# A change to a kernel

A Trainium2 kernel in raw Bass. Each change is traced through the code before it is run; then its result is given, and at the end why.

## The inputs

From the reference program:

~~~python
D_MODEL = 1024
BATCH = 1
SEQ = 512
DEPTH = 1
DEC_BATCH = 8
DEC_SEQ = 1
PAST_LEN = 256
PAGE_SIZE = 128
MIX_WIDTH = D_MODEL
SB_WIDTH = MIX_WIDTH // 2
SSM_WIDTH = MIX_WIDTH - SB_WIDTH
SB_HEAD_DIM = 64
SB_HEADS = SB_WIDTH // SB_HEAD_DIM
SB_BIAS_LO = -7.0
SB_BIAS_HI = -4.0
SSM_GROUP = 16
SSM_GROUPS = SSM_WIDTH // SSM_GROUP
SSM_STATE = 64
IN_WIDTH = 3 * SB_WIDTH + SSM_WIDTH
MEM_TOKENS = 256
MEM_HEADS = 4
MEM_HEAD_DIM = D_MODEL // MEM_HEADS
D_FF = ((8 * D_MODEL // 3 + 127) // 128) * 128
CONV_W = 3
BLOCK_Q = 128
EPS = 1e-6
DT_MIN = 1e-3
DT_MAX = 1e-1
kernel_name = "hymba_s5_stickbreaking_memxattn_convffn_step"
~~~

The reference program's inputs, by name, type and shape:

~~~text
x_prompt: float32 [1, 512, 1024]
x_sample: float32 [8, 1, 1024]
cache_sb_k: float32 [1, 20, 128, 8, 64]
cache_sb_v: float32 [1, 20, 128, 8, 64]
page_table: int32 [8, 2]
state_ssm_re: float32 [1, 8, 32, 64]
state_ssm_im: float32 [1, 8, 32, 64]
state_conv: float32 [1, 8, 2, 2816]
cache_mem_k: float32 [1, 8, 256, 4, 256]
cache_mem_v: float32 [1, 8, 256, 4, 256]
mem_prompt: float32 [1, 256, 1024]
g_mix: float32 [1, 1024]
w_in: float32 [1, 1024, 2048]
sb_bias: float32 [1, 8]
lam_re: float32 [1, 32, 64]
lam_im: float32 [1, 32, 64]
log_dt: float32 [1, 32]
b_re: float32 [1, 32, 64, 16]
b_im: float32 [1, 32, 64, 16]
c_re: float32 [1, 32, 16, 64]
c_im: float32 [1, 32, 16, 64]
d_skip: float32 [1, 512]
w_glu: float32 [1, 512, 512]
b_glu: float32 [1, 512]
g_sb_out: float32 [1, 512]
g_ssm_out: float32 [1, 512]
w_out: float32 [1, 1024, 1024]
g_mem_q: float32 [1, 1024]
g_mem_kv: float32 [1, 1024]
w_mq: float32 [1, 1024, 1024]
w_mk: float32 [1, 1024, 1024]
w_mv: float32 [1, 1024, 1024]
w_mo: float32 [1, 1024, 1024]
g_ffn: float32 [1, 1024]
w_gate: float32 [1, 1024, 2816]
w_up: float32 [1, 1024, 2816]
conv_w: float32 [1, 3, 2816]
conv_b: float32 [1, 2816]
w_down: float32 [1, 2816, 1024]
g_final: float32 [1024]
~~~

## The kernel

This version passes the check below. Parts that the changes do not touch are left out, as marked.

~~~python
from contextlib import ExitStack, contextmanager
import numpy as np
import concourse.bass as bass
from concourse import mybir
F32 = mybir.dt.float32
F32R = mybir.dt.float32r
I32 = mybir.dt.int32
ALU = mybir.AluOpType
ACT = mybir.ActivationFunctionType
AX = mybir.AxisListType
P = 128
D = 1024
KT = D // P
TP = 512
NS = 8
T = TP + NS
HALF = T // 2
EPS = 1e-6
SBW = 512
AT = SBW // P
HEADS = 8
DH = 64
PAGES = 2
PAIRS = 16
GP = 32
CH = 4
NCH = TP // CH
MT = 256
MH = 4
LANE = 32
FF = 2816
FT = FF // P
DOWN_CHUNKS = (8, 8, 6)
N_U, N_Q, N_K, N_V, N_GLU, N_MK, N_MV, N_OUT, N_MQ, N_MO, N_GU, N_DOWN, N_END = (
# ... lines 35 to 39 left out
COL = {}
# ... lines 41 to 44 left out
NCOL = _at
TWO_PI_INV = float(np.float32(1.0 / (2.0 * np.pi)))
ROUND = 12582912.0
TWO_PI_A = 6.28125
TWO_PI_B = 0.0019350051879882812
TWO_PI_C = float(2.0 * np.pi - 6.28125 - 0.0019350051879882812)
HALF_PI = float(np.pi / 2)
PI_IN = 3.1415925
class Order:
    def __init__(self, eng, sem):
        self.eng, self.sem, self.count = eng, sem, 0
    def done(self, ins):
        ins.then_inc(self.sem, 1)
        self.count = self.count + 1
        self.eng.wait_ge(self.sem, self.count)
    @contextmanager
    def loop(self, turns, per_turn):
        start = self.count
        with self.eng.Fori(0, turns) as i:
            self.count = i * per_turn + start
            yield i
        self.count = start + turns * per_turn
def build(nc, xT, memT, wblk, cols_d, bc_d, dskip_d, consts_d, pages_d, kpool, vpool, kmem, vmem,
          conv_prev_rows,
          y_out, k_out, v_out, vs_out, ssm_out_d, gate_out, conv_s0_out, mk_out, mv_out):
    ctx = ExitStack()
    s5ctx, midctx, xctx, ffctx, sbctx = (ExitStack() for _ in range(5))
    def sem(name):
        return ctx.enter_context(nc.semaphore(name))
    def sbuf(where, name, shape, dt=F32):
        return where.enter_context(nc.sbuf_tensor(name, shape, dt))
    with ctx:
        w_raw = sbuf(ctx, "w_raw", [P, 4, 1024])
        w_hi = sbuf(ctx, "w_hi", [P, 2, 1024], F32R)
        w_lo = sbuf(ctx, "w_lo", [P, 2, 1024], F32R)
        x = sbuf(ctx, "x", [P, KT, T])
        h_hi = sbuf(ctx, "h_hi", [P, KT, T], F32R)
        h_lo = sbuf(ctx, "h_lo", [P, KT, T], F32R)
        consts = sbuf(ctx, "consts", [P, 4, P])
        ident, ntri, nones, ones = (consts[:, i, :] for i in range(4))
        cols = sbuf(ctx, "cols", [P, NCOL])
        rinv = sbuf(ctx, "rinv", [P, T])
        rinv_col = sbuf(ctx, "rinv_col", [P, 5])
        acc = sbuf(ctx, "acc", [P, T])
        sq = sbuf(ctx, "sq", [P, T])
        cap = sbuf(ctx, "cap", [P, HEADS])
        never = sbuf(ctx, "never", [P, P])
        hmask = sbuf(ctx, "hmask", [P, HEADS])
        sel = sbuf(ctx, "sel", [P, 4, 4])
        page_ids = sbuf(ctx, "page_ids", [1, NS * PAGES], I32)
        ssm_out = sbuf(ctx, "ssm_out", [P, 2, PAIRS, NS + 1])
        qT = sbuf(sbctx, "qT", [P, AT, T])
        kT = sbuf(sbctx, "kT", [P, AT, T])
        vtok = sbuf(sbctx, "vtok", [P, 4, SBW])
        w2re = sbuf(s5ctx, "w2re", [P, PAIRS, P])
        w2im = sbuf(s5ctx, "w2im", [P, PAIRS, P])
        qre = sbuf(s5ctx, "qre", [P, PAIRS, CH, GP])
        qim = sbuf(s5ctx, "qim", [P, PAIRS, CH, GP])
        mt = sbuf(s5ctx, "mt", [P, PAIRS, P])
# ... lines 104 to 113 left out
        s5ctx.close()
        bmat = ere[:, :, :].rearrange("p k c -> p (k c)")[:, 0:1024].rearrange(
            "p (a k g) -> p a k g", a=2, k=PAIRS)
        ncim = ere[:, :, :].rearrange("p k c -> p (k c)")[:, 1024:1536].rearrange("p (k g) -> p k g", k=PAIRS)
        dskip = ere[:, :, :].rearrange("p k c -> p (k c)")[:, 1536:2048].rearrange("p (k g) -> p k g", k=PAIRS)
        wtre = sre[:, 0:PAIRS * P].rearrange("p (k j g) -> p k j g", k=PAIRS, j=CH)
        wtim = sim[:, 0:PAIRS * P].rearrange("p (k j g) -> p k j g", k=PAIRS, j=CH)
        sre3 = sre[:, :].rearrange("p (k c) -> p k c", k=PAIRS)
        sim3 = sim[:, :].rearrange("p (k c) -> p k c", k=PAIRS)
        uT = kT
        vs = w2re[0:NS, 0:4, :].rearrange("p k s -> p (k s)")
        tmp = vtok
        mkT = sbuf(midctx, "mkT", [P, KT, MT])
        mv = sbuf(midctx, "mv", [P, 2, D])
        memx = mv[:, :, :].rearrange("p a (b t) -> p (a b) t", t=MT)
        att = ExitStack()
        sp = sbuf(att, "sp", [P, 2, 1536])
        osb = sbuf(att, "osb", [P, AT, T])
        yT = sbuf(att, "yT", [P, AT, T])
        m_hi = sbuf(att, "m_hi", [P, KT, MT], F32R)
        m_lo = sbuf(att, "m_lo", [P, KT, MT], F32R)
        kpg = sbuf(att, "kpg", [P, 4, SBW])
        vpg = sbuf(att, "vpg", [P, 4, SBW])
        qdz = sbuf(att, "qdz", [P, AT, NS * LANE])
        dq = sbuf(att, "dq", [P, PAGES * P])
        az = sbuf(att, "az", [P, PAGES, NS, LANE])
        dz = sbuf(att, "dz", [P, 4, PAGES * NS * HEADS])
        rinv_m = sbuf(att, "rinv_m", [P, MT])
        att.close()
# ... lines 143 to 163 left out
        pj = ctx.enter_context(nc.psum_tensor("pj", [P, 4, 512], F32))
        aux = ctx.enter_context(nc.psum_tensor("aux", [P, 4, 512], F32))
# ... lines 166 to 168 left out
        consts_loaded = sem("consts_loaded")
# ... lines 170 to 211 left out
        vs_done = sem("vs_done")
        vs_read = sem("vs_read")
        states_done = sem("states_done")
        ssm_out_done = sem("ssm_out_done")
        y_done = sem("y_done")
        gelu_done = sem("gelu_done")
        y_hi_done = sem("y_hi_done")
        y_split = sem("y_split")
        qk_done = sem("qk_done")
        capped = sem("capped")
        soft_log = sem("soft_log")
        soft_done = sem("soft_done")
        never_built = sem("never_built")
        cum_done = sem("cum_done")
        a_exp = sem("a_exp")
        av_done = sem("av_done")
        o_read = sem("o_read")
        qdz_ready = sem("qdz_ready")
        masks_ready = sem("masks_ready")
        dq_copied = sem("dq_copied")
        dq_turned = sem("dq_turned")
        az_cleared = sem("az_cleared")
        dmask_ready = sem("dmask_ready")
        dx_done = sem("dx_done")
        dscore_pg = sem("dscore_pg")
# ... lines 237 to 278 left out
        def col(name, i=0, n=1):
            return cols[:, COL[name] + i:COL[name] + i + n]
        def h0(part, k):
            return col("h0_im" if part else "h0_re", NS * k, NS)
        def halves(ap):
            return ap.rearrange("p (a t) -> p a t", a=2)
        def slot(e):
            return pj[:, 2 * (e % 2):2 * (e % 2) + 2, 0:HALF]
        def raw_count(n, i=0, step=4):
            return 16 * (n // 4 + 1) + i * (16 * step // 4)
        REGION = [(0, 0, 512), (1, 128, 512), (2, 256, 512), (1, 0, 128)]
        sps = [sp[:, 0, :], sp[:, 1, :], mkT[:, :, :].rearrange("p k t -> p (k t)")[:, 0:1536]]
        def at(h, i, q0):
            bank, a, b = REGION[i]
            t = aux if h % 2 == 0 else pj
            return t[:, bank, a + q0 - 128 * i:b]
        def sp_at(h, i, q0):
            bank, a, b = REGION[i]
            return sps[h % 3][:, 512 * bank + a + q0 - 128 * i:512 * bank + b]
        def spans(h):
            t = aux if h % 2 == 0 else pj
            flat = t[:, :, :].rearrange("p b c -> p (b c)")
            return [(flat[:, a:b], sps[h % 3][:, a:b]) for a, b in ((0, 1024), (1280, 1536))]
        def page_of(m):
            c, t, s = m // 8, m // 4 % 2, m % 4
            return PAGES * (4 * c + s) + t
        def value_slot(m):
            return (vpg if m // 4 % 2 == 0 else kpg)[:, m % 4, :]
        def o_bank(pair):
            return (aux if pair % 2 == 0 else pj)[:, 3, :]
        block = ctx.enter_context(nc.Block())
        @block.sync
        def _(sp_eng):
            eng = sp_eng
            def load_block(n):
                if n >= 4:
                    eng.wait_ge(lo_done, n - 3)
                eng.dma_start(w_raw[:, n % 4, :], wblk[n]).then_inc(raw_loaded[n % 4], 16)
            def load_blocks(first, last):
                with eng.Fori(0, (last - first) // 4) as i:
                    for s in range(4):
                        eng.wait_ge(lo_done, first + s - 3 + i * 4)
                        eng.dma_start(w_raw[:, (first + s) % 4, :], wblk[i * 4 + (first + s)]).then_inc(
                            raw_loaded[(first + s) % 4], 16)
# ... lines 323 to 328 left out
            eng.dma_start(dskip[96:128], dskip_d).then_inc(s5_loaded, 16)
            eng.dma_start(consts[:, :, :], consts_d).then_inc(consts_loaded, 16)
            eng.dma_start(page_ids[:, :], pages_d).then_inc(pages_loaded, 16)
            eng.dma_start(conv_s0_out, conv_prev_rows).then_inc(stored, 16)
# ... lines 333 to 341 left out
            eng.wait_ge(pages_loaded, 16)
            def load_page(n, slot_, pool, loaded):
                page = eng.value_load(page_ids[0:1, n:n + 1], min_val=0, max_val=pool.shape[0] - 1)
                eng.dma_start(slot_, pool[bass.ds(page, 1)].rearrange("a p n -> (a p) n")).then_inc(loaded, 16)
            def load_keys(n):
                load_page(n, kpg[:, n % 4, :], kpool, kpg_loaded[n % 4])
            def load_values(m):
                n = page_of(m)
                load_page(n, value_slot(m), vpool, vpg_loaded[m % 8])
# ... lines 351 to 374 left out
            def load_kmem(b):
                eng.dma_start(kmd[:, b % 3, :], kmem[b]).then_inc(kmd_loaded[b % 3], 16)
            def load_vmem(b):
                eng.dma_start(vmd[:, b % 2, :], vmem[b]).then_inc(vmd_loaded[b % 2], 16)
# ... lines 379 to 396 left out
            eng.wait_ge(stored, 16 * 13)
        @block.gpsimd
        def _(pool):
            order = Order(pool, pool_order)
            def low(n, i=0):
                pool.wait_ge(hi_done, n + 1 + i * 4)
                nc.gpsimd.tensor_tensor(w_lo[:, n % 2, :], w_raw[:, n % 4, :], w_hi[:, n % 2, :].bitcast(F32),
                                        ALU.subtract).then_inc(lo_done, 1)
            nc.gpsimd.memset(u_first[:, :, :], 0.0)
            nc.gpsimd.memset(u_last[:, :, :], 0.0).then_inc(u_zeroed, 1)
            nc.gpsimd.memset(mt[:, :, :], 0.0).then_inc(mt_zeroed, 1)
            order.done(nc.gpsimd.memset(never[:, :], 0.0))
            nc.gpsimd.affine_select(out=never[:, :], in_=never[:, :], compare_op=ALU.is_gt, fill=-1e30, base=0,
                                    pattern=[[1, P]], channel_multiplier=-1).then_inc(never_built, 1)
            low(0)
            low(1)
            low(2)
            pool.wait_ge(powers_done, 1)
            pool.wait_ge(s5_loaded, 48)
            for i in range(CH):
                lre = sm[:, 2 * i, :].unsqueeze(2).broadcast_to([P, PAIRS, GP])
                lim = sm[:, 2 * i + 1, :].unsqueeze(2).broadcast_to([P, PAIRS, GP])
                cre, cim = cmat[:, 0], cmat[:, 1]
                qr, qi = qre[:, :, i, :], qim[:, :, i, :]
                t = q_tmp[:, :, :]
                nc.gpsimd.tensor_tensor(qr, cre, lre, ALU.mult)
                order.done(nc.gpsimd.tensor_tensor(t, cim, lim, ALU.mult))
                order.done(nc.gpsimd.tensor_tensor(qr, qr, t, ALU.subtract))
                low(3 + 3 * i)
                nc.gpsimd.tensor_tensor(qi, cim, lre, ALU.mult)
                order.done(nc.gpsimd.tensor_tensor(t, cre, lim, ALU.mult))
                order.done(nc.gpsimd.tensor_tensor(qi, qi, t, ALU.add))
                low(4 + 3 * i)
                nc.gpsimd.tensor_scalar(qi, qi, -1.0, 0.0, ALU.mult, ALU.add).then_inc(q_built, 1)
                low(5 + 3 * i)
            for n in range(15, 18):
                low(n)
            with pool.Fori(0, (N_END - N_MK) // 4) as i:
                for s in range(4):
                    low(N_MK + s, i)
        @block.tensor
        def _(pe):
            def three(parts, first, last):
                for out, s_hi, s_lo, m_hi_, m_lo_ in parts:
                    pe.matmul(out, s_hi, m_hi_, start=first, stop=False)
                    pe.matmul(out, s_hi, m_lo_, start=False, stop=False)
                    ins = pe.matmul(out, s_lo, m_hi_, start=False, stop=last)
                return ins
            def wide_three(out, stationary, moving, first, last):
                pe.matmul(out, stationary[0], moving[0], start=first, stop=False, skip_group_check=True)
                pe.matmul(out, stationary[0], moving[1], start=False, stop=False, skip_group_check=True)
                return pe.matmul(out, stationary[1], moving[0], start=False, stop=last, skip_group_check=True)
            def weight(n, kt, width=P):
                return (w_hi[:, n % 2, kt * width:(kt + 1) * width], w_lo[:, n % 2, kt * width:(kt + 1) * width])
            def ready(n, e, i=0):
                pe.wait_ge(lo_done, n + 1 + i * 4)
                if e >= 2:
                    pe.wait_ge(evacuated, e - 1 + i * 4)
            def project(n, e, i=0, split_from=None):
                ready(n, e, i)
                for kt in range(KT):
                    if split_from is not None:
                        pe.wait_ge(h_split, split_from + kt + 1)
                    hi, lo = weight(n, kt)
                    ins = three([(slot(e)[:, a, :], hi, lo, halves(h_hi[:, kt, :])[:, a, :],
                                  halves(h_lo[:, kt, :])[:, a, :]) for a in range(2)], kt == 0, kt == KT - 1)
                ins.then_inc(block_done, 1)
            def feature_sums(bank, widths):
                at_ = 0
                for b, w in enumerate(widths):
                    ins = pe.matmul(aux[:, bank + b, 0:w], ones, acc[:, at_:at_ + w], start=True, stop=True)
                    at_ += w
                return ins
            project(0, 0, split_from=0)
            pe.wait_ge(consts_loaded, 16)
            pe.wait_ge(acc_added, 8)
            feature_sums(0, (HALF, HALF))
            for i in range(4):
                pe.matmul(aux[:, 2, i:i + 1], acc[:, P * i:P * (i + 1)], ones[:, 0:1], start=True, stop=True)
            ins = pe.matmul(aux[0:NS, 2, 4:5], acc[:, TP:T], ones[:, 0:1], start=True, stop=True)
            ins.then_inc(stats_done, 1)
            for n in range(1, 4):
                project(n, n)
            pe.wait_ge(wt_built, 1)
            pe.wait_ge(root_done, 1)
            for g in range(8):
                b, wt = g // 2, (wtre, wtim)[g % 2]
                if g >= 4:
                    pe.wait_ge(w2_copied, g - 3)
                for r in range(4):
                    ins = pe.transpose(aux[:, g % 4, P * r:P * (r + 1)],
                                       wt[:, 4 * b + r].rearrange("p j g -> p (j g)"), ident)
                ins.then_inc(wt_turned, 1)
            pe.wait_ge(w2_copied, 5)
            pe.wait_ge(negc_done, 1)
            for k in range(PAIRS):
                out = aux[:, 0, GP * k:GP * (k + 1)]
                pe.matmul(out, wtre[:, k].rearrange("p j g -> p (j g)"), cmat[:, 0, k, :], start=True, stop=False)
                ins = pe.matmul(out, wtim[:, k].rearrange("p j g -> p (j g)"), ncim[:, k, :], start=False, stop=True)
            ins.then_inc(kernel_done, 1)
            def chunk_states(b):
# ... lines 498 to 502 left out
                if b >= 2:
                    pe.wait_ge(v_read, b - 1)
                for part, w2 in enumerate((w2re, w2im)):
                    for r in range(4):
                        k = 4 * b + r
# ... lines 508 to 542 left out
            def group(q):
                return slice(GP * q, GP * (q + 1))
# ... lines 545 to 556 left out
            for a in range(4):
                for term in range(3):
                    for q in range(4):
# ... lines 560 to 562 left out
                        ins = pe.matmul(pj[group(q), 0, NS * a:NS * (a + 1)], stationary, moving,
                                        start=(a == 0 and term == 0), stop=(a == 3 and term == 2),
                                        skip_group_check=True)
            ins.then_inc(y_done, 1)
            def scores(h):
                pair, r0 = h // 2, DH * (h % 2)
                if h == 0:
                    pe.wait_ge(gelu_done, 1)
                    pe.wait_ge(evacuated, 16)
                if h >= 2:
                    pe.wait_ge(a_exp, h - 1)
                for i in range(4):
                    pe.matmul(at(h, i, P * i), kT[r0:r0 + DH, pair, P * i:P * (i + 1)],
                              qT[r0:r0 + DH, pair, P * i:TP], start=(i < 3), stop=False,
                              skip_group_check=True)
                for i in range(4):
                    ins = pe.matmul(at(h, i, P * i)[:, 0:P], ident, never[:, :], start=False, stop=(i == 3),
                                    skip_group_check=True)
                ins.then_inc(qk_done, 1)
            def cumulate(h):
                pe.wait_ge(soft_done, h + 1)
                for i in range(4):
                    for j in range(i, 4):
                        ins = pe.matmul(at(h, i, P * j), ntri if i == j else nones, sp_at(h, j, P * j),
                                        start=False, stop=(j == 3), skip_group_check=True)
                ins.then_inc(cum_done, 1)
            def values(h):
                pair, r0 = h // 2, DH * (h % 2)
                pe.wait_ge(a_exp, h + 1)
                if h % 2 == 0 and pair >= 2:
                    pe.wait_ge(o_read, pair - 1)
                for i in range(4):
                    ins = pe.matmul(o_bank(pair)[r0:r0 + DH, P * i:TP], vtok[:, i, DH * h:DH * (h + 1)],
                                    sp_at(h, i, P * i), start=(i == 0), stop=(i == 3), skip_group_check=True)
                ins.then_inc(av_done, 1)
            def dcol(t, b, pair):
                at_ = (t * NS + b) * HEADS + 2 * pair
                return slice(at_, at_ + 2)
            def decode_scores(n):
                b, t = n // PAGES, n % PAGES
                pe.wait_ge(kpg_loaded[n % 4], 16 * (n // 4 + 1))
                for pair in range(AT):
                    at_ = LANE * b + 14 - 2 * b
                    ins = pe.matmul(aux[LANE * pair:LANE * (pair + 1), 0, P * t:P * (t + 1)],
                                    qdz[:, pair, at_:at_ + LANE], kpg[:, n % 4, P * pair:P * (pair + 1)],
                                    start=(n == 0), stop=(n == NS * PAGES - 1), skip_group_check=True)
                ins.then_inc(dscore_pg, 1)
            def decode_values(g):
                c, t = divmod(g, 2)
                for s in range(4):
                    m = 4 * g + s
                    pe.wait_ge(vpg_loaded[m % 8], 16 * (m // 8 + 1))
                for s in range(4):
                    flat = az[:, t].rearrange("p b w -> p (b w)")
                    at_ = LANE * (4 * c + s) + 8 - 8 * c
                    ins = pe.matmul(aux[LANE * s:LANE * (s + 1), 1, :], flat[:, at_:at_ + LANE],
                                    value_slot(4 * g + s), start=(g == 0), stop=(g == 3), skip_group_check=True)
                ins.then_inc(dav_pg, 1)
            pe.wait_ge(never_built, 1)
            scores(0)
            scores(1)
# ... lines 624 to 631 left out
            for g in range(2):
                pe.wait_ge(lo_done, N_GLU + g + 1)
                for j in range(2):
# ... lines 635 to 637 left out
                    if e == N_GLU:
                        pe.wait_ge(acc_added, 12)
                        pe.matmul(aux[:, 2, 0:MT], ones, acc[:, 0:MT], start=True, stop=False)
                        pe.matmul(aux[:, 2, 0:MT], ones, acc[:, MT:2 * MT], start=False, stop=True).then_inc(
                            stats_done, 1)
                    pe.wait_ge(evacuated, e - 1)
# ... lines 644 to 658 left out
            def memory_keys(m):
                n, e = N_MK + m, N_MK + 2 + m
                ready(n, e)
                for kt in range(KT):
                    hi, lo = weight(n, kt)
                    ins = three([(slot(e)[:, 0, 0:MT], hi, lo, m_hi[:, kt, :], m_lo[:, kt, :])],
                                kt == 0, kt == KT - 1)
                ins.then_inc(block_done, 1)
# ... lines 667 to 670 left out
            W = NS * HEADS
            for t, ones_ in ((0, ntri), (1, nones)):
                pe.matmul(aux[:, 0, 2 * P:2 * P + W], ones_, dz[:, 1, W * t:W * (t + 1)], start=(t == 0), stop=(t == 1))
            pe.matmul(aux[:, 0, 2 * P + W:2 * P + 2 * W], ntri, dz[:, 1, W:2 * W], start=True, stop=True).then_inc(
                dcum_done, 1)
            memory_keys(2)
# ... lines 677 to 699 left out
            with pe.Fori(0, 2) as i:
                for s in range(4):
                    n = N_MV + s
                    pe.wait_ge(lo_done, n + 1 + i * 4)
                    if s % 2 == 0:
                        pe.wait_ge(evacuated, i * 4 + (N_MV + 2) if s == 2 else i * 3 + (N_MV + 1))
                    pair, part = divmod(s, 2)
                    for tt in range(2):
# ... lines 708 to 723 left out
            def mem_scores(h):
                if h == 0:
                    pe.wait_ge(evacuated, N_MO + 2)
                    pe.wait_ge(root_done, 5)
                if h >= 2:
                    pe.wait_ge(p_exp, 4 * (h - 1))
                for qt in range(4):
                    for dd in range(2):
                        ins = pe.matmul(aux[:, 2 * (h % 2) + qt // 2, MT * (qt % 2):MT * (qt % 2 + 1)],
                                        qm[:, 2 * h + dd, P * qt:P * (qt + 1)], mkT[:, 2 * h + dd, :],
                                        start=(dd == 0), stop=(dd == 1))
                ins.then_inc(s_done, 1)
            def lane(h):
                return slice(LANE * h, LANE * (h + 1))
            def window(f, b):
                at_ = LANE * b + NS - 1 - b
                return qz[f // 4][:, f % 4, at_:at_ + LANE]
            def decode_keys(b):
                pe.wait_ge(kmd_loaded[b % 3], 16 * (b // 3 + 1))
                for dd in range(2):
                    for h in range(MH):
                        f = 2 * h + dd
                        ins = pe.matmul(pj[lane(h), 3, 0:MT], window(f, b), kmd[:, b % 3, MT * f:MT * (f + 1)],
                                        start=(b == 0 and dd == 0), stop=(b == NS - 1 and dd == 1),
                                        skip_group_check=True)
                ins.then_inc(kmd_used, 1)
            def memory_decode_values(b):
                pe.wait_ge(vmd_loaded[b % 2], 16 * (b // 2 + 1))
                for t in range(2):
                    flat = pz[:, t].rearrange("p c w -> p (c w)")
                    for h in range(MH):
                        at_ = LANE * (MH * b + h) + NS - 1 - b
                        ins = pe.matmul(pj[lane(h), 1, 0:MT], flat[:, at_:at_ + LANE],
                                        vmd[:, b % 2, D * t + MT * h:D * t + MT * (h + 1)],
                                        start=(b == 0 and t == 0), stop=(b == NS - 1 and t == 1),
                                        skip_group_check=True)
                ins.then_inc(vmd_used, 1)
# ... lines 761 to 825 left out
        def _(act):
            order = Order(act, act_order)
            def high(n, i=0, step=4):
                act.wait_ge(raw_loaded[n % 4], raw_count(n, i, step))
                if n >= 2:
                    act.wait_ge(block_done, n - 1 + i * step)
                nc.scalar.activation(w_hi[:, n % 2, :], w_raw[:, n % 4, :], ACT.Copy).then_inc(hi_done, 1)
            def square(src, width, j, i=0, per=0):
                if not (isinstance(j, int) and j == 0):
                    act.wait_ge(acc_added, j + i * per)
                nc.scalar.activation(sq[:, 0:width], src, ACT.Square).then_inc(sq_ready, 1)
            def root(group, out, src, features):
                act.wait_ge(stats_done, group + 1)
                nc.scalar.activation(out, src, ACT.Sqrt, scale=1.0 / features, bias=eps_col).then_inc(root_done, 1)
            def split_high(kt, gain):
                nc.scalar.activation(h_hi[:, kt, :], x[:, kt, :], ACT.Copy, scale=col(gain, kt)).then_inc(
                    h_hi_done, 1)
            eps_col = EPS
# ... lines 844 to 905 left out
            for a in range(AT):
                nc.scalar.activation(h_hi[:, AT + a, :], yT[:, a, :], ACT.Copy).then_inc(y_hi_done, 1)
            def soft(h):
                act.wait_ge(capped, h + 1)
                for _, run in spans(h):
                    ins = nc.scalar.activation(run, run, ACT.Exp, bias=col("sb_bias", h))
                order.done(ins)
                for _, run in spans(h):
                    ins = nc.scalar.activation(run, run, ACT.Ln, bias=1.0)
                ins.then_inc(soft_log, 1)
# ... lines 916 to 962 left out
            for s in range(8):
                kt = (AT + s) % KT
                act.wait_ge(mix_scaled, s + 1)
                src = yT if kt >= AT else osb
                nc.scalar.activation(h_hi[:, kt, :], src[:, kt % AT, :], ACT.Copy).then_inc(h_hi_done, 1)
                high(N_MV + 2 + s)
            def residual(base, j0):
                with act.Fori(0, 2) as i:
                    for s in range(4):
                        high(base + 2 + s, i)
                        act.wait_ge(evacuated, base + 3 + s + i * 4)
                        square(x[:, i * 4 + s, :], T, j0 + s, i, 4)
            def next_norm(group, gain, free):
                act.wait_ge(block_done, free)
                for kt in range(KT):
                    split_high(kt, gain)
                    if kt == 1:
                        root(group, halves(rinv[:, :]), sums01, D)
# ... lines 981 to 985 left out
            def mem_exp(h):
                act.wait_ge(smax_done, h + 1)
                if h >= 2:
                    act.wait_ge(pt_done, 2 * (h - 1))
                for qt in range(4):
                    nc.scalar.activation(prob[:, h % 2, qt, :],
                                         aux[:, 2 * (h % 2) + qt // 2, MT * (qt % 2):MT * (qt % 2 + 1)], ACT.Exp,
                                         bias=stat[:, h % 2, 0, qt:qt + 1],
                                         accum_out=stat[:, h % 2, 1, qt:qt + 1]).then_inc(p_exp, 1)
# ... lines 995 to 999 left out
            for h in range(MH):
# ... lines 1001 to 1014 left out
                act.wait_ge(o_done, h + 1)
                nc.scalar.activation(h_hi[:, 2 * h:2 * h + 2, 0:TP], pj[:, 2:4, :], ACT.Copy).then_inc(o_hi, 1)
            act.wait_ge(do_turned, 1)
            do_tiles = pj[:, 0, 0:2 * P].rearrange("p (d h r) -> p h d r", d=2, h=MH)[:, :, :, 0:NS]
# ... lines 1019 to 1047 left out
        def _(dve):
            order = Order(dve, dve_order)
            tt, ts, stt = nc.vector.tensor_tensor, nc.vector.tensor_scalar, nc.vector.scalar_tensor_tensor
            def add_square(j, first, width=T, group=0, i=0, per=0):
                dve.wait_ge(sq_ready, j + 1 + i * per)
                if first:
                    if group:
                        dve.wait_ge(stats_done, group)
                    nc.vector.tensor_copy(acc[:, 0:width], sq[:, 0:width]).then_inc(acc_added, 1)
                else:
                    dve.wait_ge(acc_added, j + i * per)
                    tt(acc[:, 0:width], acc[:, 0:width], sq[:, 0:width], ALU.add).then_inc(acc_added, 1)
            def split_low(kt, gain, at_):
                dve.wait_ge(h_hi_done, at_)
                stt(out=h_lo[:, kt, :], in0=x[:, kt, :], scalar=col(gain, kt), in1=h_hi[:, kt, :].bitcast(F32),
                    op0=ALU.mult, op1=ALU.subtract).then_inc(h_split, 1)
            def invert(group, out=None):
                dve.wait_ge(root_done, group + 1)
                out = rinv[:, :] if out is None else out
                nc.vector.reciprocal(out, out).then_inc(rinv_done, 1)
                dve.wait_ge(rinv_done, group + 1)
            def v(i):
                return sm[:, i, :]
            def cmul(out_re, out_im, a_re, a_im, b_re, b_im, t, signal=None):
                tt(t[0], a_re, b_re, ALU.mult)
                tt(t[1], a_im, b_im, ALU.mult)
                tt(t[2], a_re, b_im, ALU.mult)
                order.done(tt(t[3], a_im, b_re, ALU.mult))
                tt(out_re, t[0], t[1], ALU.subtract)
                ins = tt(out_im, t[2], t[3], ALU.add)
                if signal is None:
                    order.done(ins)
                else:
                    ins.then_inc(signal, 1)
                    dve.wait_ge(signal, 1)
# ... lines 1083 to 1127 left out
            def wide(i):
                return v(i).unsqueeze(2).broadcast_to([P, PAIRS, GP])
# ... lines 1130 to 1176 left out
            def project_read(n):
                dve.wait_ge(block_done, n + 1)
                if n < N_K:
                    stt(out=halves(qT[:, n - N_Q, :]), in0=slot(n), scalar=DH ** -0.5, in1=halves(rinv[:, :]),
                        op0=ALU.mult, op1=ALU.mult).then_inc(evacuated, 1)
                else:
                    tt(halves(kT[:, n - N_K, :]), slot(n), halves(rinv[:, :]), ALU.mult).then_inc(evacuated, 1)
            def pairs_of(e, b):
                return e[:, 4 * b:4 * b + 4, :].rearrange("p k c -> p (k c)")
# ... lines 1186 to 1203 left out
            def turn_back(b):
                er, ei = pairs_of(ere, b), pairs_of(eim, b)
                t = [tmp[:, i, :] for i in range(4)]
                tw = [a.rearrange("p (k c) -> p k c", k=4) for a in t]
                out_re, out_im = (a[:, 4 * b:4 * b + 4, 1:NCH + 1] for a in (sre3, sim3))
                tt(t[0], t[1], er, ALU.mult)
                order.done(tt(t[2], t[3], ei, ALU.mult))
                order.done(tt(out_re, tw[0], tw[2], ALU.subtract))
                tt(t[0], t[1], ei, ALU.mult)
                order.done(tt(t[2], t[3], er, ALU.mult))
                tt(out_im, tw[0], tw[2], ALU.add).then_inc(states_done, 1)
                dve.wait_ge(states_done, b + 1)
# ... lines 1216 to 1227 left out
            cmul(out_re, out_im, h0s[0], h0s[1], lam1[0], lam1[1], t)
            for part, out in enumerate((out_re, out_im)):
                ins = tt(out, out, aux[:, 0, P * part:P * (part + 1)].rearrange("p (k b) -> p k b", b=NS), ALU.add)
            ins.then_inc(vs_read, 1)
            nc.vector.tensor_copy(ssm_out[:, 0, :, NS:NS + 1], sre3[:, :, NCH:NCH + 1]).then_inc(ssm_out_done, 1)
# ... lines 1233 to 1235 left out
                dve.wait_ge(block_done, N_V + 2 * pair + 2)
                if pair == 1:
                    ts(vs, aux[0:NS, 1, :], rinv_col[0:NS, 4:5], None, ALU.mult).then_inc(vtail_read, 1)
                tt(vtok[:, :, 2 * P * pair:2 * P * (pair + 1)],
                   pj[:, 2 * pair:2 * pair + 2, :].rearrange("p b (t c) -> p (b t) c", t=2),
                   rinv_col[:, 0:4].unsqueeze(2).broadcast_to([P, 4, 2 * P]), ALU.mult).then_inc(evacuated, 2)
            dve.wait_ge(y_done, 5)
            nc.vector.memset(az[:, :, :, :], 0.0).then_inc(az_cleared, 1)
            order.done(nc.vector.memset(qdz[:, :, :], 0.0))
            slots = qdz[:, :, :].rearrange("p a (b w) -> p a b w", w=LANE)
            nc.vector.tensor_copy(slots[0:DH, :, :, 14], qT[0:DH, :, TP:T])
            nc.vector.tensor_copy(slots[DH:P, :, :, 15], qT[DH:P, :, TP:T]).then_inc(qdz_ready, 1)
            nc.vector.tensor_reduce(hmask[:, :], ident.rearrange("p (m h) -> p h m", h=HEADS), AX.X, ALU.add)
            nc.vector.tensor_reduce(sel[:, :, :].rearrange("p s c -> p (s c)"), ident.rearrange("p (m h) -> p m h", h=HEADS),
                                    AX.X, ALU.add).then_inc(masks_ready, 1)
            order.done(ts(cap[:, :], col("sb_bias", 0, HEADS), -1.0, 40.0, ALU.mult, ALU.add))
            for a in range(AT):
                dve.wait_ge(y_hi_done, a + 1)
                tt(h_lo[:, AT + a, :], yT[:, a, :], h_hi[:, AT + a, :].bitcast(F32), ALU.subtract).then_inc(
                    y_split, 1)
            def read_pair(pair):
                dve.wait_ge(av_done, 2 * pair + 2)
                nc.vector.tensor_copy(osb[:, pair, 0:TP], o_bank(pair)).then_inc(o_read, 1)
            def cap_scores(h):
                dve.wait_ge(qk_done, h + 1)
                if h == 2:
                    dve.wait_ge(kv_stored, 16 * 3)
                if h >= 3:
                    dve.wait_ge(av_done, h - 2)
                for src, run in spans(h):
                    ins = ts(run, src, cap[:, h:h + 1], None, ALU.min)
                ins.then_inc(capped, 1)
            cap_scores(0)
            cap_scores(1)
            for h in range(HEADS):
                if h >= 2:
                    cap_scores(h)
                dve.wait_ge(soft_log, h + 1)
                for src, run in spans(h):
                    ins = stt(out=run, in0=src, scalar=col("sb_bias", h), in1=run, op0=ALU.add, op1=ALU.max)
                ins.then_inc(soft_done, 1)
                if h >= 3 and h % 2 == 1:
                    read_pair((h - 3) // 2)
                if 2 <= h < 6:
                    add_square(8 + h - 2, h == 2, 2 * MT, 1)
            read_pair(3)
            invert(1, rinv_m[:, :])
            for kt in range(KT):
                stt(out=memx[:, kt, :], in0=memx[:, kt, :], scalar=col("g_mem_kv", kt), in1=rinv_m[:, :],
                    op0=ALU.mult, op1=ALU.mult).then_inc(m_scaled, 1)
            for m in range(AT):
                dve.wait_ge(sig_done, m + 1)
                tt(halves(yT[:, m, :]), slot(m), halves(yT[:, m, :]), ALU.mult).then_inc(evacuated, 1)
            def split_memory(first, last):
                for kt in range(first, last):
                    dve.wait_ge(m_hi_done, kt + 1)
                    tt(m_lo[:, kt, :], memx[:, kt, :], m_hi[:, kt, :].bitcast(F32), ALU.subtract).then_inc(m_split, 1)
            def read_keys(m):
                dve.wait_ge(block_done, N_MK + m + 1)
                nc.vector.tensor_copy(mkT[:, m, :], slot(N_MK + 2 + m)[:, 0, 0:MT]).then_inc(evacuated, 1)
# ... lines 1296 to 1340 left out
            for s in range(8):
# ... lines 1342 to 1349 left out
                src = yT if kt >= AT else osb
                tt(h_lo[:, kt, :], src[:, kt % AT, :], h_hi[:, kt, :].bitcast(F32), ALU.subtract).then_inc(h_split, 1)
            def residual(base, group, j0):
                for s in range(8):
                    dve.wait_ge(block_done, base + s + 1)
                    tt(halves(x[:, s, :]), slot(s), halves(x[:, s, :]), ALU.add).then_inc(evacuated, 1)
                    add_square(j0 + s, s == 0, T, group)
            def next_norm(group, gain, at_):
                split_low(0, gain, at_ + 1)
                split_low(1, gain, at_ + 2)
                invert(group)
                for kt in range(2, KT):
                    split_low(kt, gain, at_ + kt + 1)
# ... lines 1363 to 1379 left out
            def mem_max(h):
                dve.wait_ge(s_done, h + 1)
                if h >= 2:
                    dve.wait_ge(p_ready, h - 1)
                banks = aux[:, 2 * (h % 2):2 * (h % 2) + 2, :].rearrange("p b (q k) -> p (b q) k", q=2)
                nc.vector.tensor_reduce(stat[:, h % 2, 0, :], banks, AX.X, ALU.max, negate=True).then_inc(
                    smax_done, 1)
            def mem_norm(h):
                dve.wait_ge(p_exp, 4 * (h + 1))
                order.done(nc.vector.reciprocal(stat[:, h % 2, 2, :], stat[:, h % 2, 1, :]))
                tt(prob[:, h % 2], prob[:, h % 2],
                   stat[:, h % 2, 2, :].unsqueeze(2).broadcast_to([P, 4, MT]), ALU.mult).then_inc(p_ready, 1)
# ... lines 1392 to 1395 left out
            dve.wait_ge(kmd_used, NS)
            nc.vector.tensor_reduce(dstat[:, 0:1], pj[:, 3, 0:MT], AX.X, ALU.max, negate=True).then_inc(
                drow_max, 1)
            dve.wait_ge(drow_exp, 1)
            order.done(nc.vector.reciprocal(dstat[:, 2:3], dstat[:, 1:2]))
            ts(drow[:, :], drow[:, :], dstat[:, 2:3], None, ALU.mult).then_inc(drow_ready, 1)
            for h in range(MH):
# ... lines 1403 to 1405 left out
                tt(h_lo[:, 2 * h:2 * h + 2, 0:TP], pj[:, 2:4, :], h_hi[:, 2 * h:2 * h + 2, 0:TP].bitcast(F32),
                   ALU.subtract).then_inc(o_lo, 1)
                if h + 2 < MH:
                    mem_norm(h + 2)
            dve.wait_ge(do_hi, 1)
            tt(h_lo[:, :, TP:T].rearrange("p (h d) b -> p h d b", d=2),
               pj[:, 0, 0:2 * P].rearrange("p (d h r) -> p h d r", d=2, h=MH)[:, :, :, 0:NS],
               h_hi[:, :, TP:T].rearrange("p (h d) b -> p h d b", d=2).bitcast(F32),
               ALU.subtract).then_inc(do_lo, 1)
            residual(N_MO, 5, 28)
            next_norm(5, "g_ffn", 24)
            nc.vector.memset(gate[:, :, 0:2], 0.0).then_inc(gate_pads, 1)
            dve.wait_ge(gate_pads, 1)
            with order.loop(FT // 2, 4) as i:
                for c in range(2):
                    def tap(name):
                        return cols[:, bass.ds(i * 2 + (COL[name] + c), 1)]
                    def prev(r):
                        return cols[:, bass.ds(i * (4 * NS) + (COL["conv_prev"] + 2 * NS * c + NS * r), NS)]
# ... lines 1425 to 1440 left out
                    tt(a_lo[:, i * 2 + c, :], conv[:, c, :], a_hi[:, i * 2 + c, :].bitcast(F32),
                       ALU.subtract).then_inc(a_split, 1)
            for m in range(KT):
                e = N_DOWN + 2 + m
# ... lines 1445 to 1451 left out
def kernel(**inputs):
# ... lines 1453 to 1456 left out
    def tiles(m):
        return m.T.reshape(-1, P, m.shape[0]).transpose(1, 0, 2)
    def column_block(w, c, width=P):
        b = w[:, c * width:(c + 1) * width].reshape(-1, P, width).transpose(1, 0, 2).reshape(P, -1)
        return np.pad(b, ((0, 0), (0, 1024 - b.shape[1])))
    w_in = a["w_in"][0]
    def half_blocks(w):
        return [column_block(w[D // 2 * part:D // 2 * (part + 1)], c, 2 * P)
                for c in range(w.shape[1] // (2 * P)) for part in range(2)]
# ... lines 1466 to 1475 left out
    def vector(v):
        return v.reshape(-1, P).T
    def states(m):
        m = m.reshape((PAIRS, 2, 64) + m.shape[2:])
        return np.moveaxis(m, 0, 2).reshape((P, PAIRS) + m.shape[3:])
    conv_w = a["conv_w"][0]
    parts = dict(
        g_mix=vector(a["g_mix"][0]), g_mem_q=vector(a["g_mem_q"][0]), g_mem_kv=vector(a["g_mem_kv"][0]),
        g_ffn=vector(a["g_ffn"][0]), g_final=vector(a["g_final"]), g_sb=vector(a["g_sb_out"][0]),
        g_ssm=vector(a["g_ssm_out"][0]), b_glu=vector(a["b_glu"][0]),
        conv_w0=vector(conv_w[0]), conv_w1=vector(conv_w[1]), conv_w2=vector(conv_w[2]),
        conv_b=vector(a["conv_b"][0]),
# ... lines 1488 to 1502 left out
    consts = np.stack([np.eye(P), -np.tril(np.ones((P, P))), -np.ones((P, P)), np.ones((P, P))], axis=1)
    kc, vc = a["cache_sb_k"][0], a["cache_sb_v"][0]
    km, vm = a["cache_mem_k"][0], a["cache_mem_v"][0]
    data = [
        tiles(np.concatenate([a["x_prompt"][0], a["x_sample"][:, 0]])),
        tiles(a["mem_prompt"][0]),
        np.stack(blocks), cols, bc.reshape(P, 4, PAIRS, GP), dskip, consts.astype(f),
        a["page_table"].reshape(1, -1),
        kc.reshape(-1, P, AT, P).transpose(0, 3, 2, 1).reshape(-1, P, SBW),
# ... lines 1512 to 1520 left out
    for i, m in enumerate(data):
        arrays[f"in_{i}"] = np.ascontiguousarray(m)
        args.append(nc.dram_tensor(f"in_{i}", m.shape, mybir.dt.from_np(m.dtype), kind="ExternalInput").ap())
    for i, shape in enumerate(shapes):
        args.append(nc.dram_tensor(f"out_{i}", shape, F32, kind="ExternalOutput").ap())
# ... lines 1526 to 1528 left out
    def rows(m):
        return m.transpose(2, 1, 0).reshape(m.shape[2], -1)
# ... lines 1531 to 1542 left out
~~~

## The check

Each version is built for the chip and then run in the instruction-level simulator with its race detector on. The run must end, and the outputs must be finite and agree with the reference within bounds. A version can fail by a data race, a semaphore race, a deadlock, NaN or inf, wrong values, a read of memory that it has not written, or a refusal by the build. The simulator fills memory that was never written with NaN and refuses most reads of bytes that still belong to an earlier tile.

## Change 1, to the kernel above

~~~diff
--- before.py
+++ after.py
@@ -80,14 +80,20 @@
         x = sbuf(ctx, "x", [P, KT, T])
         h_hi = sbuf(ctx, "h_hi", [P, KT, T], F32R)
         h_lo = sbuf(ctx, "h_lo", [P, KT, T], F32R)
+        with ExitStack() as under:
+            consts_r = sbuf(under, "consts_r", [P, 3, P], F32R)
         consts = sbuf(ctx, "consts", [P, 4, P])
-        ident, ntri, nones, ones = (consts[:, i, :] for i in range(4))
+        ident_r, ntri_r, nones_r = (consts_r[:, i, :] for i in range(3))
+        ident, ntri, nones = (t.bitcast(F32) for t in (ident_r, ntri_r, nones_r))
+        ones = consts[:, 3, :]
         cols = sbuf(ctx, "cols", [P, NCOL])
         rinv = sbuf(ctx, "rinv", [P, T])
         rinv_col = sbuf(ctx, "rinv_col", [P, 5])
         acc = sbuf(ctx, "acc", [P, T])
         sq = sbuf(ctx, "sq", [P, T])
         cap = sbuf(ctx, "cap", [P, HEADS])
+        with ExitStack() as under:
+            never_r = sbuf(under, "never_r", [P, P], F32R)
         never = sbuf(ctx, "never", [P, P])
         hmask = sbuf(ctx, "hmask", [P, HEADS])
         sel = sbuf(ctx, "sel", [P, 4, 4])
@@ -123,10 +129,14 @@
         uT = kT
         vs = w2re[0:NS, 0:4, :].rearrange("p k s -> p (k s)")
         tmp = vtok
+        with ExitStack() as under:
+            sp_lo2 = sbuf(under, "sp_lo2", [P, 1536], F32R)
         mkT = sbuf(midctx, "mkT", [P, KT, MT])
         mv = sbuf(midctx, "mv", [P, 2, D])
         memx = mv[:, :, :].rearrange("p a (b t) -> p (a b) t", t=MT)
         att = ExitStack()
+        with ExitStack() as under:
+            sp_lo = sbuf(under, "sp_lo", [P, 2, 1536], F32R)
         sp = sbuf(att, "sp", [P, 2, 1536])
         osb = sbuf(att, "osb", [P, AT, T])
         yT = sbuf(att, "yT", [P, AT, T])
@@ -221,6 +231,9 @@
         capped = sem("capped")
         soft_log = sem("soft_log")
         soft_done = sem("soft_done")
+        sp_hi_done = sem("sp_hi_done")
+        sp_split = sem("sp_split")
+        consts_rounded = sem("consts_rounded")
         never_built = sem("never_built")
         cum_done = sem("cum_done")
         a_exp = sem("a_exp")
@@ -295,6 +308,16 @@
         def sp_at(h, i, q0):
             bank, a, b = REGION[i]
             return sps[h % 3][:, 512 * bank + a + q0 - 128 * i:512 * bank + b]
+        def hi_at(h, i, q0):
+            bank, a, b = REGION[i]
+            return sp_hi(h)[:, 512 * bank + a + q0 - 128 * i:512 * bank + b]
+        def lo_at(h, i, q0):
+            bank, a, b = REGION[i]
+            return lo_of(h)[:, 512 * bank + a + q0 - 128 * i:512 * bank + b]
+        def lo_of(h):
+            return (sp_lo[:, 0, :], sp_lo[:, 1, :], sp_lo2[:, :])[h % 3]
+        def sp_hi(h):
+            return (h_hi, h_lo)[h % 2][:, 0:4, :].rearrange("p a t -> p (a t)")[:, 0:1536]
         def spans(h):
             t = aux if h % 2 == 0 else pj
             flat = t[:, :, :].rearrange("p b c -> p (b c)")
@@ -406,8 +429,11 @@
             nc.gpsimd.memset(u_last[:, :, :], 0.0).then_inc(u_zeroed, 1)
             nc.gpsimd.memset(mt[:, :, :], 0.0).then_inc(mt_zeroed, 1)
             order.done(nc.gpsimd.memset(never[:, :], 0.0))
-            nc.gpsimd.affine_select(out=never[:, :], in_=never[:, :], compare_op=ALU.is_gt, fill=-1e30, base=0,
-                                    pattern=[[1, P]], channel_multiplier=-1).then_inc(never_built, 1)
+            order.done(nc.gpsimd.affine_select(out=never[:, :], in_=never[:, :], compare_op=ALU.is_gt, fill=-1e30,
+                                               base=0, pattern=[[1, P]], channel_multiplier=-1))
+            nc.gpsimd.tensor_copy(never_r[:, :], never[:, :]).then_inc(never_built, 1)
+            pool.wait_ge(consts_loaded, 16)
+            nc.gpsimd.tensor_copy(consts_r[:, :, :], consts[:, 0:3, :]).then_inc(consts_rounded, 1)
             low(0)
             low(1)
             low(2)
@@ -478,6 +504,7 @@
             for n in range(1, 4):
                 project(n, n)
             pe.wait_ge(wt_built, 1)
+            pe.wait_ge(consts_rounded, 1)
             pe.wait_ge(root_done, 1)
             for g in range(8):
                 b, wt = g // 2, (wtre, wtim)[g % 2]
@@ -576,15 +603,16 @@
                               qT[r0:r0 + DH, pair, P * i:TP], start=(i < 3), stop=False,
                               skip_group_check=True)
                 for i in range(4):
-                    ins = pe.matmul(at(h, i, P * i)[:, 0:P], ident, never[:, :], start=False, stop=(i == 3),
+                    ins = pe.matmul(at(h, i, P * i)[:, 0:P], ident_r, never_r[:, :], start=False, stop=(i == 3),
                                     skip_group_check=True)
                 ins.then_inc(qk_done, 1)
             def cumulate(h):
-                pe.wait_ge(soft_done, h + 1)
+                pe.wait_ge(sp_split, h + 1)
                 for i in range(4):
                     for j in range(i, 4):
-                        ins = pe.matmul(at(h, i, P * j), ntri if i == j else nones, sp_at(h, j, P * j),
-                                        start=False, stop=(j == 3), skip_group_check=True)
+                        for part in (hi_at(h, j, P * j), lo_at(h, j, P * j)):
+                            ins = pe.matmul(at(h, i, P * j), ntri_r if i == j else nones_r, part,
+                                            start=False, stop=(j == 3), skip_group_check=True)
                 ins.then_inc(cum_done, 1)
             def values(h):
                 pair, r0 = h // 2, DH * (h % 2)
@@ -1245,6 +1273,7 @@
             slots = qdz[:, :, :].rearrange("p a (b w) -> p a b w", w=LANE)
             nc.vector.tensor_copy(slots[0:DH, :, :, 14], qT[0:DH, :, TP:T])
             nc.vector.tensor_copy(slots[DH:P, :, :, 15], qT[DH:P, :, TP:T]).then_inc(qdz_ready, 1)
+            dve.wait_ge(consts_rounded, 1)
             nc.vector.tensor_reduce(hmask[:, :], ident.rearrange("p (m h) -> p h m", h=HEADS), AX.X, ALU.add)
             nc.vector.tensor_reduce(sel[:, :, :].rearrange("p s c -> p (s c)"), ident.rearrange("p (m h) -> p m h", h=HEADS),
                                     AX.X, ALU.add).then_inc(masks_ready, 1)
@@ -1256,6 +1285,8 @@
             def read_pair(pair):
                 dve.wait_ge(av_done, 2 * pair + 2)
                 nc.vector.tensor_copy(osb[:, pair, 0:TP], o_bank(pair)).then_inc(o_read, 1)
+            def parts(h):
+                return [(run, sp_hi(h)[:, a:b], lo_of(h)[:, a:b]) for (a, b), (_, run) in zip(((0, 1024), (1280, 1536)), spans(h))]
             def cap_scores(h):
                 dve.wait_ge(qk_done, h + 1)
                 if h == 2:
@@ -1274,6 +1305,14 @@
                 for src, run in spans(h):
                     ins = stt(out=run, in0=src, scalar=col("sb_bias", h), in1=run, op0=ALU.add, op1=ALU.max)
                 ins.then_inc(soft_done, 1)
+                dve.wait_ge(soft_done, h + 1)
+                for run, hi, _ in parts(h):
+                    ins = nc.vector.tensor_copy(hi, run)
+                ins.then_inc(sp_hi_done, 1)
+                dve.wait_ge(sp_hi_done, h + 1)
+                for run, hi, lo in parts(h):
+                    ins = tt(lo, run, hi.bitcast(F32), ALU.subtract)
+                ins.then_inc(sp_split, 1)
                 if h >= 3 and h % 2 == 1:
                     read_pair((h - 3) // 2)
                 if 2 <= h < 6:
~~~

### Trace

1. The hunks, in order.
- Allocation: `consts_r` [P,3,P] F32R is opened and closed in `under` just before `consts`. `ident`, `ntri`, `nones` become F32 views of `consts_r`; `ones` stays `consts[:, 3, :]`.
- `never_r` [P,P] F32R is opened and closed just before `never`.
- `sp_lo2` [P,1536] F32R is opened and closed before `mkT`; `sp_lo` [P,2,1536] F32R before `sp`.
- New semaphores `sp_hi_done`, `sp_split`, `consts_rounded`.
- Helpers `hi_at`, `lo_at`, `lo_of`, `sp_hi`; the last uses `h_hi` or `h_lo` tiles 0:4, flat columns 0:1536.
- Pool: `never` copied to `never_r` (carries `never_built`); `consts[:, 0:3, :]` copied to `consts_r` after `consts_loaded`.
- PE waits `consts_rounded` before the `wt` transposes.
- `scores` masks with `ident_r`, `never_r`; `cumulate` waits `sp_split` and issues hi and lo matmuls.
- DVE waits `consts_rounded` before `hmask` and `sel`; `parts` added; after `soft_done` it writes `hi`, then `lo`.

2. Addresses. Each `under` tensor is freed before the next allocation, so it is meant to lie under it: `consts_r` (1536 B) under `consts` (2048 B), `never_r` under `never` (512 B), `sp_lo` under `sp` (12288 B), `sp_lo2` (6144 B) under `mkT` (8192 B). Space does not grow. `lo_of(h)` is therefore the same bytes as `sps[h % 3]`, under another name.

3. Pool. `order.done` follows the memset and the `affine_select`, so the copy to `never_r` reads finished data. The copy is exactly in place, element for element. Values 0 and -1e30 still mask after rounding. `consts_r` is written after `pool.wait_ge(consts_loaded, 16)`; 0, 1, -1 round exactly. Sync issues the `consts` DMA before any printed wait on `lo_done` that could depend on `low(0)`; lines 323 to 328 are left out. The copy covers bytes 0:1536 per partition; PE reads `ones` at 1536:2048, which is disjoint. Readers of `ident` on PE come after `pe.wait_ge(consts_rounded, 1)`, those on DVE after the new DVE wait. The mask matmul follows `pe.wait_ge(never_built, 1)`. All of these are ordered.

4. DVE split, semaphores. For h = 0: `soft_done` reaches 1, DVE waits 1, copies, `sp_hi_done` 1, waits 1, subtracts, `sp_split` 1; PE waits `sp_split >= 1`. For h = 7 all counts are 8. One increment per head from one engine, no ambiguity. `lo = run - hi` is in place at equal offsets. No cycle: `sp_split` depends only on `soft_log`, as `soft_done` did.

5. Reuse of `sp_hi` across heads. Head h+2 overwrites the buffer `cumulate(h)` reads. The copy for h+2 follows `dve.wait_ge(soft_log, h + 3)` and `cap_scores(h+2)`, which waits `qk_done >= h + 3`; `scores(h+2)` waits `a_exp >= h + 1`, the exp of the cumulated head h. The ACT lines are left out, but `qk_done` sits on a matmul, and the Trainium skill, TensorE: Matmul & The Clock Gate, states that matmuls complete in program order; a `cumulate(h)` issued before `scores(h+2)` is then finished. Closed.

6. Are `h_hi` and `h_lo` tiles 0:3 free? Columns 0:1536 span tiles 0, 1 and most of 2 (3 × 520 = 1560). The last projections reading them are the V blocks; `scores(0)` waits `evacuated >= 16`, and DVE writes `hi` after `qk_done >= 1`. The GLU input lives in `h_hi[:, AT + a, :]`, tiles 4 to 7, disjoint. Tiles 0:3 are rewritten after `mix_scaled`, well after attention. The S5 decode matmuls precede `scores` on PE. No conflict found.

7. Who writes what `cumulate` reads? `parts` covers flat columns 0:1024 and 1280:1536. `cumulate` reads `hi_at(h, j, P*j)` and `lo_at(h, j, P*j)`, where q0 = 128j cancels the offset:
- j = 0: bank 0, 0:512.
- j = 1: 512 + 128 = 640:1024.
- j = 2: 1024 + 256 = 1280:1536.
- j = 3: 512:640.
All lie within the written spans, under the names `h_hi`/`h_lo` and `sp_lo`/`sp_lo2`. Shapes against `at(h, i, P*j)`: i = 0, j = 1 gives 128:512, 384 wide; i = 1, j = 3 gives 384:512, 128 wide. They match.

8. Flags. `stop=(j == 3)` now falls on both parts. The Trainium skill, PSUM — Partial Sum Buffer, states that `last_mm` has no effect on the bits, so the second matmul still adds; `skip_group_check=True` is set. Both operands are F32R, the pairing `three` uses. `hi` is produced by a DVE copy into an F32R tile, `lo` by a subtract into F32R, the pattern of `h_lo`. `lo` is itself rounded, an error of second order at most. The transposes use `ident` as an F32 view with F32 `wt`: dtypes agree.

9. Names over the same bytes. Does a later access under the old name read bytes last written under the new one? After `lo` is written under `sp_lo`, ACT is next: `values` reads `sp_at(h, i, P*i)` after `a_exp`, whose instruction (lines 916 to 962, left out) writes the weights into `sp`. If it reads only PSUM and writes the spans, `sp` regains those bytes before `values` reads them; columns read are the same four ranges as step 7. That write follows `cum_done`, so it is ordered after the reads of `lo`. The cumulation uses `ntri`, the triangle with its diagonal, so the exponent is in PSUM but for the head's bias and does not need `run` again. Next head on the buffer: `cap_scores(h+3)` writes `run` after `av_done >= h + 1`.
`sps[2]` is `mkT`; its last attention use, head 5, ends with the read in `values(5)` after that ACT write, and `read_keys` then overwrites `mkT[:, m, :]` whole.

10. Use of a closed tensor. `consts_r`, `never_r` and `sp_lo` are accessed after their context closed. The passing kernel closes `s5ctx` and `att` at allocation time and uses their tensors later, so closing only releases the address. The new point is one instruction reading a name and writing the alias: the tracker sees the read first, then the write. After the copy, bytes 0:1536 belong to `consts_r` and every later reader uses that name, since `ident`, `ntri`, `nones` were rebound; `consts[:, 0:3, :]` and `never` are not read again. `ones` lies outside the overwritten range. Whether ownership is kept per byte or per tensor, and whether the build accepts F32R reads of a location also written as F32, the Trainium skill does not say; separate names give each F32R tensor only rounding writers.

11. Weighing. No certain fault was found. The riskiest new access is DVE writing `hi` into `h_hi`/`h_lo` while PE may read them, closed by `dve.wait_ge(qk_done, h + 1)` in `cap_scores`; next is the aliasing of `sp_lo` with `sp`, closed by the `cum_done` and `av_done` chain. Residual risks are a build refusal over F32R and a stale-owner read on the aliases. The forecast is a pass.

Verdict before the run: it passes the check (chance of passing: 66 in 100).

### Result

The version passed the check. It also gave the right result on a Trainium2 chip.

## Why change 1 passed

A near version read memory that it had not written, or went out of bounds:

~~~text
RuntimeError: Attempt to read data for sbuf tensor consts (id: 13) accessed memory that's potentially conflicting with
  - consts_r (line 75, 
~~~

From that version to this one:

~~~diff
--- before.py
+++ after.py
@@ -84,6 +84,7 @@
             consts_r = sbuf(under, "consts_r", [P, 3, P], F32R)
         consts = sbuf(ctx, "consts", [P, 4, P])
-        ident, ntri, nones, ones = (consts[:, i, :] for i in range(4))
         ident_r, ntri_r, nones_r = (consts_r[:, i, :] for i in range(3))
+        ident, ntri, nones = (t.bitcast(F32) for t in (ident_r, ntri_r, nones_r))
+        ones = consts[:, 3, :]
         cols = sbuf(ctx, "cols", [P, NCOL])
         rinv = sbuf(ctx, "rinv", [P, T])
~~~

The easiest place to break was the alias of `consts_r` under `consts`. `nc.gpsimd.tensor_copy(consts_r[:, :, :], consts[:, 0:3, :])` rewrites the first 3 × 128 × 4 = 1536 bytes of each partition under the new name. The deciding rule comes from the check and the message, not from a skill page: the simulator refuses most reads under one name of bytes that another tensor wrote last.

The line that keeps this version right is `ident, ntri, nones = (t.bitcast(F32) for t in (ident_r, ntri_r, nones_r))`. The `pe.transpose` calls and the `tensor_reduce` calls for `hmask` and `sel` now read under `consts_r`, after the waits on `consts_rounded`. `ones = consts[:, 3, :]` covers bytes 1536 to 2048, which the copy leaves alone.

The near version still bound `ident` to `consts[:, 0, :]`. Its message names a read of `consts` conflicting with `consts_r`, but not the instruction; likely it is the first transpose of `wt`. The original kernel has that same binding, safe there because no second tensor wrote those bytes.

The constants 0, 1 and -1 should survive rounding, so the near version's fault is likely one of names only; no chip run of it is shown. This version was run on one, with the right result.

The trace in hindsight. Step 10 decided it: after the copy, later readers of bytes 0:1536 use `consts_r`, and `ones` lies outside.

The result settles step 10's doubts for this kernel: reading `ones` under `consts` after the write to `consts_r` was accepted, so ownership is not per whole tensor; the build accepted the F32R aliases and the read-then-write copy.

Step 2 assumed the allocator's reuse; the message confirms it for `consts_r`. Steps 5 and 9 rested on left-out ScalarE and TensorE lines, step 6 partly on the left-out S5 decode operands, step 3 on left-out Sync lines. Step 11 ranked the `h_hi` write riskiest, not the `consts` alias where the near version failed.

To carry over. When a change lays a second tensor over the bytes of an existing one and writes through the new name, list every later reader of those bytes and check that each was rebound to the name that wrote last. For most reads, views of the old name are safe only over ranges that the new write does not cover, or that the old name has written again since.
